# A change to a kernel

A Trainium2 kernel in raw Bass. Each change is traced through the code before it is run; then its result is given, and at the end why.

## The inputs

From the reference program:

~~~python
D_MODEL = 1024
BATCH = 1
SEQ = 512
DEPTH = 1
N_HEADS = 8
HEAD_DIM = 64
ATT_WIDTH = N_HEADS * HEAD_DIM
PATTERNS = ((128, 1), (512, 4), (2048, 16))
SSM_GROUPS = 16
SSM_GROUP_CH = 16
SSM_WIDTH = SSM_GROUPS * SSM_GROUP_CH
SSM_STATE = 64
D_FF = 2048
CONV_W = 3
IN_WIDTH = 3 * ATT_WIDTH + SSM_WIDTH + 2 * D_MODEL
EPS = 1e-6
NEG_INF = -1e30
DEPTH_2 = 2
MIX_WIDTH = D_MODEL
ATTN_HEADS = 8
ATTN_HEAD_DIM = 64
ATTN_DIM = ATTN_HEADS * ATTN_HEAD_DIM
CONV_DIM = D_MODEL // 4
CONV_WIDTH = 3
POOL_WINDOWS = (2, 4, 8, 16)
N_POOL_GROUPS = len(POOL_WINDOWS)
POOL_DIM = D_MODEL // 4
POOL_GD = POOL_DIM // N_POOL_GROUPS
D_FF_2 = 2816
Q_BLOCK = 128
RMS_EPS = 1e-6
SPLIT_SIZES = (ATTN_DIM, ATTN_DIM, ATTN_DIM, CONV_DIM, CONV_DIM, CONV_DIM, POOL_DIM)
IN_PROJ_WIDTH = sum(SPLIT_SIZES)
SPLIT_POINTS = tuple(int(v) for v in np.cumsum(SPLIT_SIZES)[:-1])
_drawn_inputs = setup_inputs
def setup_inputs(seed=0):
    out = dict(first_inputs(seed))
    for name, value in second_inputs(seed + 1).items():
        if name != "x":
            out[name + "_2"] = value
    return out
def setup_inputs(seed=0):
    import zlib
    import numpy as np
    out = dict(_drawn_inputs(seed))
    spreads = {}
    factors = {'g_mix': 8.0,
     'b_gate': 8.0,
     'a_re': 64.0,
     'a_im': 60.408,
     'log_dt': 64.0,
     'b_re': 64.0,
     'b_im': 64.0,
     'c_re': 64.0,
     'c_im': 64.0,
     'b_glu': 8.0,
     'g_ffn': 6.137,
     'b_conv': 8.0}
    for name, (base, spread) in spreads.items():
        noise = np.random.default_rng([zlib.crc32(name.encode()), seed]).standard_normal(out[name].shape)
        drawn = base * np.exp(spread * noise) if base else spread * noise
        out[name] = __import__('jax').numpy.asarray(drawn.astype(out[name].dtype))
    for name, factor in factors.items():
        out[name] = (out[name] * factor).astype(out[name].dtype)
    return out
~~~

## The kernel

This version passes the check below. Parts that the changes do not touch are left out, as marked.

~~~python
from collections import namedtuple
from contextlib import ExitStack
import concourse.bass as bass
from concourse import mybir
F32 = mybir.dt.float32
F32R = mybir.dt.float32r
ALU = mybir.AluOpType
ACT = mybir.ActivationFunctionType
P = 128
T = 512
D = 1024
DC = D // P
# ... lines 13 to 20 left out
STRIDE = 4
# ... lines 22 to 25 left out
IN1, MERGE1, OUT1 = 0, 15, 19
# ... lines 27 to 48 left out
                  ("w_glu", 512), ("pool_w", 256)):
    TABS[_name] = (_at, _n)
    _at += _n
# ... lines 52 to 57 stand in the diff
NORMS = 3 * LAYERS + 1
TWO_PI_1, TWO_PI_2, TWO_PI_3 = 6.28125, 0.0019350051879882812, 3.0199159819567e-07
INV_TWO_PI = 0.15915494309189535
# ... lines 61 to 64 left out
        self.eng, self.sem, self.at, self.calls = eng, sem, 0, 0
# ... lines 66 to 74 left out
def program(nc, d):
    ctx = ExitStack()
    with ctx:
        def sb(name, shape, dt=F32):
            return ctx.enter_context(nc.sbuf_tensor(name, shape, dt))
        def sem(name):
            return ctx.enter_context(nc.semaphore(name))
# ... lines 82 to 85 left out
        u_hi = sb("u_hi", [P, DC, T], F32R)
# ... lines 87 to 98 left out
        mod = sb("mod", [P, 48])
        amp = sb("amp", [P, 16])
# ... lines 101 to 112 left out
        def slot(n, k=1):
            return arena[:, n * T:(n + k) * T]
# ... lines 115 to 136 left out
        a_turned = [slot(8, 4), slot(4, 4)]
# ... lines 138 to 144 left out
        C_grown = in_h("C_grown", 0, [2, SSM_TILES, STRIDE + 1, 32])
        K_small = in_h("K_small", 5, [SSM_TILES, P])
        ada_in_h = in_h("ada_in_h", 5, [6, D])
# ... lines 148 to 152 left out
        ada_in_u = nc.alloc_sbuf_tensor_at("ada_in_u", [P, DC, D], F32, offset=u_at)
# ... lines 154 to 159 left out
        within = f_all[:, 6 * T:8 * T].rearrange("p (i n) -> p i n", i=SSM_TILES)
        B_turn = slot(12, 4).rearrange("p (r i n) -> p r i n", r=2, i=SSM_TILES)
# ... lines 162 to 169 stand in the diff
        gate_sum, shift_sum, gate2_sum = slot(20, 2), slot(18, 4), slot(24, 2)
        x_sq = slots(0, 8)
        banks = [ctx.enter_context(nc.psum_tensor(n, [P, T], F32)) for n in
                 ("unit_bank0", "unit_bank1", "stat_bank", "score0", "score1", "mix0", "mix1", "out_bank")]
        unit_bank, stat_bank, score, mix, out_bank = banks[0:2], banks[2], banks[3:5], banks[5:7], banks[7]
        def columns(bank, first=0, n=TB, width=P):
            return bank.rearrange("p (s w) -> p w s", w=width)[:, 0, first:first + n]
# ... lines 177 to 180 left out
        first_gf_sum, first_root_u = columns(mix[0]), mix[0][:, 0:TB]
        f_run, gf_run, cross_run = score[0][:], score[1][:], mix[0][:]
        first_f_run, first_gf_run = mix[0][:], mix[1][:]
        z_bank = banks[3:7]
        halves = (slice(0, T // 2), slice(T // 2, T))
        half_bank, half_rows = (unit_bank[1], unit_bank[0]), (stat_bank, mix[0])
        sum_bank = (mix[1], *score, unit_bank[0])
        last_sum, root_last = out_bank[:, 0:TB], out_bank[:, TB:2 * TB]
        carry = stat_bank
        x_ux = mix
        group_bank = (*unit_bank, score[1])
        joined_bank = mix[1]
        def last_bank(r):
            return unit_bank[1] if r % 3 == 2 else joined_bank
        def scaled_bank(r):
            return mix[0], (joined_bank if r % 3 == 2 else unit_bank[1])
        consts_loaded = sem("consts_loaded")
# ... lines 198 to 204 stand in the diff
        zeroed = sem("zeroed")
        raw_loaded = [sem(f"raw_loaded{i}") for i in range(2)]
# ... lines 207 to 219 left out
        hi_ready = sem("hi_ready")
        lo_ready = sem("lo_ready")
        unit_done = sem("unit_done")
        taken = [sem(f"taken{i}") for i in range(2)]
# ... lines 224 to 228 left out
        mod_ready = sem("mod_ready")
# ... lines 230 to 234 left out
        ux_ready = sem("ux_ready")
        uhi_ready = sem("uhi_ready")
        u_ready = sem("u_ready")
# ... lines 238 to 244 left out
        B_padded, B_turned, B_ready = sem("B_padded"), sem("B_turned"), sem("B_ready")
# ... lines 246 to 286 left out
        def ffn2(l, s, half=0):
# ... lines 288 to 299 left out
        def _(sp_eng):
            e = sp_eng
            e.dma_start(cols[:], d["cols"]).then_inc(cols_loaded, 16)
            def load(p, s, src, n):
                if not isinstance(p, int) or p > 0:
                    e.wait_ge(lo_ready, 2 * p + s - 1)
                e.dma_start(raw[:, s, 0:n], src).then_inc(raw_loaded[s], 16)
            def load_pairs(p0, w, first, pairs):
                n = w.shape[2]
                with e.Fori(0, pairs) as i:
# ... lines 310 to 318 stand in the diff
            for s in range(2):
                load(0, s, d["w_in"][s], D)
            e.dma_start(third_raw[:], d["w_in"][2]).then_inc(third_loaded, 16)
            load_ada_first(1, second_loaded)
            load(IN1 + 1, 1, d["w_in"][3], D)
# ... lines 324 to 326 left out
            def by_step(ap, n):
                return ap.rearrange("p h (s k) -> p h s k", s=STRIDE)[:, :, n, :]
            load(IN1 + 2, 0, d["w_in"][4], D)
            for s in range(2):
                e.wait_ge(taken[s], 2)
            for m in range(STRIDE):
                for q in range(4):
                    e.dma_start(head_of(us_chunk[32 * m:32 * m + 32], q),
                                by_step(us[32 * q:32 * q + 32], STRIDE - 1 - m)).then_inc(us_chunked, 16)
                if m == 1:
                    load(IN1 + 2, 1, d["w_in"][5], D)
            load_pairs(3, d["w_in"], 6, 5)
            e.wait_ge(k_taken, 2)
            for m in range(STRIDE):
                at = 32 * (STRIDE - 1 - m)
# ... lines 342 to 348 left out
            def load_ada_gate(k, loaded):
                if k >= 4:
                    e.wait_ge(ada_added, loaded + 2 * (k - 3))
                row = k if loaded == 0 else DC + 3 * k + 2
                e.dma_start(ada_gate[:, k % 4, :], d["w_ada_rows"][row]).then_inc(ada_loaded[k], 16)
            def load_ada_shift(k):
# ... lines 355 to 358 left out
                for h in range(2):
                    e.dma_start(ada_shift[k % 3][:, h * D:(h + 1) * D], d["w_ada_rows"][DC + 3 * k + h]).then_inc(
# ... lines 361 to 371 left out
            def load_first(q, w, first):
                for s in range(2):
# ... lines 374 to 377 left out
                    e.dma_start(first_raw[:, s, :], w[first + s]).then_inc(first_loaded[s], 16)
            def turn_heads(l, j):
# ... lines 380 to 384 left out
                for src, out in ((q_st, q_turned), (k_st, k_turned)):
                    for h in range(2):
                        e.dma_start(out[HD * h:HD * h + HD, :], src[HD - HD * h:P - HD * h, :]).then_inc(qk_turned, 16)
# ... lines 388 to 438 left out
        def _(e):
            def split_one(p, s, n):
                e.wait_ge(hi_ready, 2 * p + s + 1)
# ... lines 442 to 470 left out
            e.memset(slot(8, 4), 0.0)
# ... lines 472 to 481 left out
                double(n)
                square_angle()
# ... lines 484 to 490 stand in the diff
            e.sem_inc(turn_ready, 1)
            e.wait_ge(hi_ready, 4)
            e.tensor_tensor(w_lo[:, 1, 0:D], raw[:, 1, 0:D], as32(w_hi[:, 1, 0:D]), ALU.subtract).then_inc(lo_ready, 1)
            split_pairs(IN1 + 2, MERGE1 - IN1 - 2, D)
# ... lines 495 to 512 left out
            def split_next(q, last, n, p):
# ... lines 514 to 522 left out
                for c in range(0 if q == FIRST_OF_NORM else DC - 2):
                    e.wait_ge(uhi_ready, DC * (1 + q) + c + 1)
                    e.wait_ge(u_full, (DC - 2) * (q - 1 if q else 0) + c + 1)
                    e.tensor_tensor(u_lo[:, c, :], u_all[:, c, :], as32(u_hi[:, c, :]),
                                    ALU.subtract).then_inc(u_ready, 1)
# ... lines 528 to 548 left out
        def _(e):
# ... lines 550 to 580 left out
            def group_high(s, c):
                e.matmul(group_bank[s][:], group_weights(s)[0][:, c * P:(c + 1) * P], u_hi[:, c, :], start=c == 0,
                         stop=False)
            def group_rest(s, c, last=False):
                mm = e.matmul(group_bank[s][:], group_weights(s)[0][:, c * P:(c + 1) * P], u_lo[:, c, :], start=False,
                              stop=last)
                if last:
                    mm.then_inc(unit_done, 1)
# ... lines 589 to 623 left out
            def first_units(q, inserts={}):
                def low(c):
                    if c < DC - 2:
                        e.wait_ge(u_ready, DC + (DC - 2) * q + c + 1)
# ... lines 628 to 635 left out
                for c in EIGHT:
                    e.wait_ge(uhi_ready, DC * (1 + q) + c + 1)
# ... lines 638 to 696 left out
            def first_norm():
                def sums():
                    e.wait_ge(cross_ready, 1)
                    token_sums(out_bank, f_acc).then_inc(sums_ready, 1)
                    token_sums(mix[0], gf_acc).then_inc(cross_sums, 1)
                first_units(FIRST_OF_NORM, {3: sums, 4: lambda: spread(1, inv_f, stat_bank),
                                            6: lambda: spread(2, inv_u, mix[1])})
            def norm(r, p):
# ... lines 705 to 707 left out
                token_sums(out_bank, f_sq, first=False).then_inc(sums_ready, 1)
# ... lines 709 to 734 left out
            def mixer2(l):
# ... lines 736 to 746 left out
                def head_pair(j):
# ... lines 748 to 773 left out
                    unit(pm + 2 * j + 1, 1, from_u, from_u_lo, range(DC // 2, DC), first=DC // 2, signal="last", begin=False)
# ... lines 775 to 786 left out
                for m in range(2):
                    e.wait_ge(pool_in, 2 * l + m + 1)
                    e.matmul(score[m][:], pool_w[:, m, :], pooled[:, m, :], start=True, stop=True).then_inc(pool_done, 1)
# ... lines 790 to 794 left out
                with e.Fori(0, DC // 2) as i:
                    unit(pm + MIX2_IN + i, 0, from_h, from_h_lo, EIGHT,
                         before=cat_chunk)
# ... lines 798 to 807 stand in the diff
                for b in range(blocks):
                    mm = e.transpose(bank[:, b * P:(b + 1) * P], ada_row[m][:, b * P:(b + 1) * P], tab("ident"))
                mm.then_inc(mod_turned, 1)
            def sum_rows(bank):
                e.wait_ge(ada_added, 6 * DC)
                for q in range(4):
                    mm = e.matmul(bank[32 * q:32 * q + 32, :], tab("ones", 0, 32), shift_sum[:, q * T:(q + 1) * T],
                                  start=True, stop=True)
                mm.then_inc(ada_used, 1)
            def reduce_ada(bank, added, src, n):
                e.wait_ge(ada_added, added)
                for c in range(n):
                    mm = e.matmul(bank[:, c:c + 1], src[:, c * P:(c + 1) * P], tab("ones", 0, 1), start=True,
# ... lines 821 to 823 left out
            for _ in range(8):
                e.matmul(mix[1][:], cols[:, 0:P], cols[:, 0:T], start=True, stop=True)
            e.wait_ge(cact_ready, 1)
# ... lines 827 to 859 stand in the diff
                    group_low(s, c)
                ada_part(1, 4 + s)
            ada_part(1, 6)
# ... lines 863 to 873 stand in the diff
                if c > 4:
                    both(group_rest, c - 1, u_ready)
            both(group_rest, DC - 1, u_ready, True)
            for c in range(4, DC):
                group_high(2, c)
                group_rest(2, c)
                group_low(2, c, c == DC - 1)
            e.wait_ge(B_padded, 1)
            for n, bank in enumerate((score[0], *mix, out_bank)):
                for m in range(4):
                    t = 4 * n + m
                    mm = e.transpose(bank[:, m * P:(m + 1) * P],
                                     B_grown[:, t // SSM_TILES, t % SSM_TILES, :, :].rearrange("p m c -> p (m c)"),
                                     tab("ident"))
                mm.then_inc(B_turned, 1)
            def inputs():
                e.wait_ge(B_ready, 4)
                e.wait_ge(us_chunked, 16 * 4 * STRIDE)
                for n, bank in enumerate((*score, *mix)):
# ... lines 893 to 907 left out
            def outputs(n):
                e.wait_ge(scan_ready, 2 * n + 2)
                e.wait_ge(within_loaded, 16 * STRIDE)
# ... lines 911 to 1050 left out
        def _(e):
# ... lines 1052 to 1054 left out
            def refill(p, s, n=D):
                if not isinstance(p, int) or p > 0:
                    e.wait_ge(unit_done, 2 * p + s - 1)
                loads = p + 1 if s or (isinstance(p, int) and p == 0) else p
                e.wait_ge(raw_loaded[s], 16 * loads)
                e.activation(w_hi[:, s, 0:n], raw[:, s, 0:n], ACT.Copy).then_inc(hi_ready, 1)
# ... lines 1061 to 1064 left out
            def token_root(out, src):
                e.activation(out, src, ACT.Sqrt, bias=eps[:], scale=1.0 / D).then_inc(root_ready, 1)
            def f_squares(p, s, part, c, g):
# ... lines 1068 to 1071 left out
                if g is not None:
                    e.activation(gf_sq, fc, ACT.Square, scale=g(c)).then_inc(fsq_ready, 1)
# ... lines 1074 to 1076 left out
            def norm(r, p, part, g):
# ... lines 1078 to 1093 left out
                if not ahead:
                    for hf, cs in enumerate(halves):
# ... lines 1096 to 1099 left out
                        e.activation(root_last[:, at], last_sum[:, at], ACT.Sqrt, bias=eps[:],
                                     scale=1.0 / D).then_inc(half_root, 1)
# ... lines 1102 to 1118 left out
                e.activation(gf_sq, last_bank(r)[:], ACT.Square, scale=g(DC - 1)).then_inc(fsq_ready, 1)
                e.activation(f[:, DC - 1, :], last_bank(r)[:], ACT.Copy).then_inc(last_kept, 1)
                for c in range(DC):
                    e.wait_ge(x_ready, DC * r + c + 1)
                    gain = col("norm_g", 2 * r * DC + c)
                    e.activation(u_hi[:, c, :], x[:, c, :], ACT.Identity, scale=gain).then_inc(uhi_ready, 1)
# ... lines 1125 to 1127 left out
                    if c < DC - 2:
                        e.activation(u_all[:, c, :], x[:, c, :], ACT.Identity, scale=gain).then_inc(u_full, 1)
# ... lines 1130 to 1135 left out
            def first_norm(p):
                def high(p, s, c):
# ... lines 1138 to 1141 left out
                    e.activation(uc, xc, ACT.Identity, scale=final_gain[:, bass.ds(c, 1)]).then_inc(uhi_ready, 1)
                def squares(p, s, c):
# ... lines 1144 to 1146 left out
                    e.activation(gf_sq, xc, ACT.Square, scale=col("g_final", c)).then_inc(fsq_ready, 1)
                def pair(i):
                    for s in range(2):
                        refill(p + i + 1, s)
# ... lines 1151 to 1157 left out
                refill(p + 1, 0)
# ... lines 1159 to 1166 left out
                refill(p + 1, 1)
                e.wait_ge(spread_ready, 2)
                e.activation(rstd[:], mix[1][:], ACT.Copy).then_inc(rstd_ready, 1)
# ... lines 1170 to 1175 stand in the diff
                e.activation(u_hi[:, c, :], x_ux[c % 2][:], ACT.Identity, bias=mod[:, c:c + 1]).then_inc(uhi_ready, 1)
            e.wait_ge(cols_loaded, 16)
# ... lines 1178 to 1188 left out
                e.wait_ge(ada_used, used)
                e.activation(ada_row[m], row, ACT.Copy).then_inc(row_ready, 1)
# ... lines 1191 to 1206 stand in the diff
                e.wait_ge(unit_done, s + 1)
                e.activation(us[:, s, :].rearrange("p (s k) -> p s k", s=STRIDE),
                             unit_bank[s].rearrange("p (k s) -> p s k", s=STRIDE), ACT.Copy).then_inc(taken[s], 1)
            def stage_q(bank):
                e.activation(q_st, bank[:], ACT.Copy, scale=-ATT_SCALE).then_inc(taken[0], 1)
            refill(in_pair(0, 1), 0)
            stage_q(group_bank[2])
            for n, bank in enumerate((score[0], *mix, out_bank)):
                e.wait_ge(B_turned, n + 1)
                e.activation(slot(12 + n), bank[:], ACT.Copy).then_inc(B_ready, 1)
            def gate(s, g):
                settled()
                e.activation(gates[:, bass.ds(g, 1), :].rearrange("p a t -> p (a t)"), unit_bank[s][:],
                             ACT.Identity, bias=col("b_gate", g)).then_inc(taken[s], 1)
# ... lines 1221 to 1223 left out
            def heads(j):
                def exps(n):
# ... lines 1226 to 1228 left out
                    e.activation(nsc[:, h, 0:W], nsc[:, h, 0:W], ACT.Exp, bias=stat[:, n:n + 1],
                                 scale=-1.0).then_inc(p_ready, 1)
                def divide(n):
# ... lines 1232 to 1234 left out
                    e.activation(nsc[:, h, 0:W], nsc[:, h, 0:W], ACT.Identity,
                                 scale=stat[:, 16 + n:17 + n]).then_inc(p_scaled, 1)
# ... lines 1237 to 1247 left out
                for n, (p, s) in enumerate(((2, 1), (3, 0), (3, 1), (4, 0))):
# ... lines 1249 to 1254 left out
                    if j == 1 and n in (1, 2):
                        e.wait_ge(k_done, n)
                        e.activation(K_small[0:32, 4 * n - 4:4 * n, :].rearrange("p i n -> p (i n)"),
                                     stat_bank[0:32, :], ACT.Copy).then_inc(k_taken, 1)
# ... lines 1259 to 1276 left out
            for m in range(2):
                e.wait_ge(glu_done, m + 1)
                e.activation(glu_s[:, m, :], score[m][:], ACT.Sigmoid, bias=col("b_glu", m)).then_inc(glu_ready, 1)
            for m in range(2):
                e.wait_ge(yy_ready, m + 1)
                e.activation(h_hi[:, 5 + m, :].rearrange("p (k s) -> p k s", s=STRIDE),
                             ssm_y[:, m, :].rearrange("p (s k) -> p k s", s=STRIDE), ACT.Copy).then_inc(yhi_ready, 1)
# ... lines 1284 to 1321 left out
            e.activation(root_f, square_sum, ACT.Sqrt, bias=eps[:], scale=1.0 / D).then_inc(x1_root, 1)
            e.wait_ge(mod_ready, 3)
            for c in range(DC):
                e.wait_ge(ux_ready, DC + c + 1)
                shift = mod[:, 24 + c:25 + c]
                e.activation(u_hi[:, c, :], ux[:, c % 2, :], ACT.Identity, bias=shift).then_inc(uhi_ready, 1)
                if c < DC - 2:
                    e.activation(u1[:, c, :], ux[:, c % 2, :], ACT.Identity, bias=shift).then_inc(u_full, 1)
            refill(FFN1 + 1, 1)
            e.preload_act_table_set("silu_and_others")
            for half in range(2):
                p0 = FFN1 + half * FFN1_HALF
                def hidden1(i, first=False):
# ... lines 1335 to 1342 left out
                    e.activation(a_pad[:, 2:T + 2], banks[0][:], ACT.Copy).then_inc(first_taken if first else taken[0], 1)
# ... lines 1344 to 1363 left out
            for l in range(LAYERS):
                for s_ffn in range(2):
# ... lines 1366 to 1406 left out
                    for j in range(HEAD_PAIRS):
# ... lines 1408 to 1413 left out
                        def shrunk(h, n, step):
# ... lines 1415 to 1417 left out
                            e.activation(az, az, ACT.Exp, scale=-1.0).then_inc(act_step, 1)
                        def log(h, n, step):
# ... lines 1420 to 1422 left out
                            e.activation(az, az, ACT.Ln, bias=1.0).then_inc(softp_ready, 1)
# ... lines 1424 to 1458 left out
                    for m in range(2):
                        e.wait_ge(pool_done, 2 * l + m + 1)
                        settled()
                        e.activation(h_hi[:, 6 + m, :], score[m][:], ACT.Identity,
                                     scale=col("pool_scale", 2 * l + m)).then_inc(phi_ready, 1)
# ... lines 1464 to 1467 left out
        def _(e):
# ... lines 1469 to 1472 left out
            def passed():
                e.sem_inc(vec_passed, 1)
            def flat(ap):
                return ap.rearrange("p a t -> p (a t)")
            for free in (*taken, o_taken, o2_taken):
                e.sem_inc(free, 1)
# ... lines 1479 to 1485 left out
            e.sem_inc(prep_ready, 1)
# ... lines 1487 to 1531 left out
            b1 = slot(23)[:, 0:P].rearrange("p (i c) -> p i c", c=SSM_CH)
            b2 = slot(24)[:, 0:P].rearrange("p (i c) -> p i c", c=SSM_CH)
            for part, (x1, x2, op) in enumerate(((fre, fim, ALU.subtract), (fim, fre, ALU.add))):
                tt(b1, per_state("b_re"), wide(x1, SSM_CH), ALU.mult)
                tt(b2, per_state("b_im"), wide(x2, SSM_CH), ALU.mult)
                tt(b_bar[:, part, :, :], b1, b2, op)
# ... lines 1538 to 1545 left out
            def power_of_lam(n, m):
                tt(t1, lr_at(n), lr_at(m), ALU.mult)
                tt(t2, li_at(n), li_at(m), ALU.mult)
                tt(lr_at(n + m), t1, t2, ALU.subtract)
                tt(t1, lr_at(n), li_at(m), ALU.mult)
# ... lines 1551 to 1557 stand in the diff
                def power(part):
                    return lam[:, part, :, 0:n][:, :, :, None].broadcast_to([P, SSM_TILES, n, SSM_CH])
                p1, p2 = (arena[:, at * T:at * T + 128 * n].rearrange("p (i m c) -> p i m c", i=SSM_TILES, m=n)
                          for at in scratch)
                for part in parts:
                    tt(p1, many(re), power(part), ALU.mult)
                    tt(p2, many(im), power(1 - part), ALU.mult)
                    for h in range(2):
                        rows, ch = slice(64 * h, 64 * h + 64), slice(SSM_CH * h, SSM_CH * h + SSM_CH)
                        if part and conj:
                            step(e.scalar_tensor_tensor(out[rows, part, :, :, ch], p1[rows], -1.0, p2[rows], ALU.mult,
                                                        ALU.subtract))
                        else:
                            tt(out[rows, part, :, :, ch], p1[rows], p2[rows], ALU.add if part else ALU.subtract)
# ... lines 1572 to 1578 stand in the diff
                    w = src[:, q * T:(q + 1) * T]
                    out = total[:, q * T:(q + 1) * T] if k == DC - 1 else bank[:]
                    if k:
                        e.scalar_tensor_tensor(out, w, c_act[:, k:k + 1], bank[:], ALU.mult, ALU.add).then_inc(ada_added, 1)
                    else:
                        e.tensor_scalar(out, w, c_act[:, 0:1], None, ALU.mult).then_inc(ada_added, 1)
            def take_reduced(m, bank, at, n):
                e.wait_ge(mod_turned, m + 1)
                step(e.tensor_tensor(mod[:, at:at + n], bank[:, 0:n], col("b_ada", at, n), ALU.add))
            def amplify(n, g_name, scale):
                step(e.scalar_tensor_tensor(amp[:, 8 * n:8 * n + 8], mod[:, scale:scale + 8], 1.0,
                                            col(g_name, 0, 8), ALU.add, ALU.mult))
            def take_turned(turned, at, bank):
                e.wait_ge(mod_turned, turned)
                step(e.tensor_tensor(by_row(mod[:, at:at + 16]),
                                     bank.rearrange("p (b q r) -> p q b r", b=TB, q=4)[:, :, :, 0],
                                     by_row(col("b_ada", at, 16)), ALU.add))
            def take_half(half):
                def of_half(ap):
                    return ap.rearrange("p (h q b) -> p h q b", h=2, q=2)[:, half, :, :]
                turned = score[0][:, 0:2 * P].rearrange("p (b t q r) -> p t q b r", b=2, t=2, q=2)[:, :, :, :, 0]
                amplified = score[0][:, 2 * P:2 * P + 8]
                e.wait_ge(mod_turned, half + 1)
                step(e.tensor_tensor(of_half(mod[:, 0:8]), turned[:, 0, :, :], of_half(col("b_ada", 0, 8)), ALU.add))
                step(e.tensor_tensor(of_half(amplified), turned[:, 1, :, :], of_half(scale_bias), ALU.add))
                step(e.tensor_tensor(of_half(amp[:, 0:8]), of_half(amplified), of_half(col("g_mix", 0, 8)), ALU.mult))
                e.sem_inc(mod_ready, 1)
            def modulate(chunks):
                for c in chunks:
                    if c >= 2:
                        e.wait_ge(u_ready, c - 1)
                    e.scalar_tensor_tensor(x_ux[c % 2][:], x[:, c, :], amp[:, c:c + 1], stat_bank[:], ALU.mult,
                                           ALU.mult).then_inc(ux_ready, 1)
                    if c > chunks[0]:
                        shift_lo(c - 1)
                shift_lo(chunks[-1])
            def shift_lo(c):
# ... lines 1616 to 1630 stand in the diff
                tt(t2, im, im, ALU.mult)
                step(e.scalar_tensor_tensor(im, re, 2.0, im, ALU.mult, ALU.mult))
# ... lines 1633 to 1646 left out
            for n in (16, 32):
                double(n, 0, SSM_TILES, slot(23), slot(24))
# ... lines 1649 to 1685 left out
            def bias(j):
                for h in range(2):
                    step(e.tensor_scalar(bias_h[h], tab("dist"), col("slopes", 2 * j + h), None, ALU.mult))
            def heads(j):
# ... lines 1690 to 1703 left out
                def take_probs(n):
# ... lines 1705 to 1708 left out
                    e.tensor_copy(pT(h, b).rearrange("p i t -> p (i t)"), mix[h][:, 0:(b + 1) * P]).then_inc(
# ... lines 1710 to 1719 left out
                for n in range(0, 2 * TB, 2):
# ... lines 1721 to 1732 left out
                    if n >= 4 and j == 0:
                        grow(C_grown, STRIDE + 1, per_state("c_re"), per_state("c_im"), True, (n // 2 - 2,), (4, 6))
                        if n == 6:
                            e.sem_inc(C_ready, 1)
# ... lines 1737 to 1753 left out
            e.wait_ge(y_loaded, 16 * 4 * STRIDE)
# ... lines 1755 to 1761 left out
            for m in range(2):
                e.wait_ge(yhi_ready, m + 1)
                e.tensor_tensor(h_lo[:, 4 + m, :].rearrange("p (k s) -> p k s", s=STRIDE),
                                ssm_y[:, m, :].rearrange("p (s k) -> p k s", s=STRIDE),
                                as32(h_hi[:, 5 + m, :]).rearrange("p (k s) -> p k s", s=STRIDE),
                                ALU.subtract).then_inc(y_split, 1)
            e.wait_ge(y_split, 2)
            for i in range(DC // 2):
                for s in range(2):
# ... lines 1771 to 1774 left out
                    e.wait_ge(unit_done, 2 * p + s + 1)
                    step(e.tensor_tensor(stat_bank[:], score[s][:], g_ssm, ALU.mult))
# ... lines 1777 to 1783 stand in the diff
            take_reduced(2, out_bank, 16, DC)
            def take_update(p, s, c, gate):
                xc = flat(x[:, bass.ds(c, 1), :])
                e.wait_ge(unit_done, 2 * p + s + 1)
                e.scalar_tensor_tensor(xc, unit_bank[s][:], mod[:, bass.ds(gate + c, 1)], xc, ALU.mult,
                                       ALU.add).then_inc(taken[s], 1)
            def last_update(p, gate):
                c = DC - 1
                e.wait_ge(unit_done, 2 * p + 2)
                for cs, done in zip(halves, (x_half_taken, taken[1])):
                    e.scalar_tensor_tensor(x[:, c, cs], unit_bank[1][:, cs], mod[:, gate + c:gate + c + 1], x[:, c, cs],
# ... lines 1795 to 1801 stand in the diff
                                         ALU.add))
                    e.sem_inc(sq_used, 1)
# ... lines 1804 to 1812 left out
            take_turned(4, 24, score[1])
            amplify(1, "g_ffn", 32)
            e.sem_inc(mod_ready, 1)
            e.wait_ge(x1_spread, 1)
            for c in range(DC):
                if c >= 2:
                    e.wait_ge(u_full, c - 1)
                e.scalar_tensor_tensor(ux[:, c % 2, :], x[:, c, :], amp[:, 8 + c:9 + c], stat_bank[:], ALU.mult,
                                       ALU.mult).then_inc(ux_ready, 1)
            for c in range(DC - 2, DC):
                e.wait_ge(uhi_ready, DC + c + 1)
                e.scalar_tensor_tensor(u_lo[:, c, :], ux[:, c % 2, :], mod[:, 24 + c:25 + c], as32(u_hi[:, c, :]), ALU.add,
                                       ALU.subtract).then_inc(u_last, 1)
            step(e.memset(a_pad[:, 0:2], 0.0))
            e.sem_inc(prep_ready, 1)
            for half in range(2):
                p0 = FFN1 + half * FFN1_HALF
                def hidden1(i, first=False):
                    c = HALF1 * half + i
                    if first:
# ... lines 1833 to 1843 left out
                    if first:
                        e.wait_ge(first_done, 2)
                        e.tensor_tensor(ffn_h, score[1][:], ffn_s, ALU.mult).then_inc(first_taken, 1)
# ... lines 1847 to 1852 left out
                if half == 0:
                    hidden1(0, True)
# ... lines 1855 to 1861 stand in the diff
                else:
                    with e.Fori(0, HALF1) as i:
# ... lines 1864 to 1866 left out
            def last_halves(g):
# ... lines 1868 to 1876 left out
                def scale(hf, c, out, done):
# ... lines 1878 to 1896 left out
            def norm(r, p, take, part, g, update):
# ... lines 1898 to 1915 left out
                def chunk(p, s, c, ahead_of_last=0):
                    if ahead_of_last == 1:
                        e.wait_ge(fsq_ready, 2 * (DC * r + c) + 1)
                        cross_of(c, last_bank(r)[:])
                        e.sem_inc(taken[s], 1)
# ... lines 1921 to 1935 left out
                    e.sem_inc(fsq_added, 1)
# ... lines 1937 to 1951 left out
                e.sem_inc(cross_ready, 1)
# ... lines 1953 to 1958 left out
                for c in range(DC - 2, DC):
                    e.wait_ge(uhi_ready, DC * (2 + r) + c + 1)
# ... lines 1961 to 1973 left out
            def first_norm(p):
# ... lines 1975 to 1978 left out
                def chunk(p, s, c, own=True, final=False):
# ... lines 1980 to 1982 left out
                    e.wait_ge(uhi_ready, 2 * DC + c + 1)
                    settled()
                    e.scalar_tensor_tensor(lo, xc, final_gain[:, bass.ds(c, 1)], as32(hi), ALU.mult,
                                           ALU.subtract).then_inc(u_ready if own else u_last, 1)
# ... lines 1987 to 1990 left out
                    e.sem_inc(cross_ready if final else fsq_added, 1)
# ... lines 1992 to 2022 left out
            for l in range(LAYERS):
                def f_out(p0, joined):
# ... lines 2025 to 2028 left out
                    if joined:
# ... lines 2030 to 2033 left out
                        e.sem_inc(taken[1], 1)
                for s_ffn in range(2):
                    r = 3 * l + 2 * s_ffn + 1
                    for half in range(2):
                        p0 = ffn2(l, s_ffn, half)
                        h0 = 16 + 44 * l + 22 * s_ffn + HALF2 * half
                        def hidden(i, first=False):
# ... lines 2041 to 2044 left out
                            g.then_inc(first_taken if first else taken[0], 1)
                            e.wait_ge(done, at + 2)
                            u = e.tensor_tensor(ffn_u, banks[1][:], rstd[:], ALU.mult)
                            u.then_inc(first_taken if first else taken[1], 1)
# ... lines 2049 to 2165 left out
                    e.tensor_tensor(k_st, score[1][:], rstd[:], ALU.mult).then_inc(first_taken, 1)
# ... lines 2167 to 2194 left out
def _layout(a):
# ... lines 2196 to 2207 left out
    def state(v):
        return v.reshape(SSM_TILES, P).T
    def state_ch(v):
        return v.reshape(SSM_TILES, P, SSM_CH).transpose(1, 0, 2).reshape(P, -1)
    parts = {
# ... lines 2213 to 2218 left out
        "inv_head": inv_head.reshape(P, 32).astype(np.float32), "inv_w": (1.0 / windows).astype(np.float32),
# ... lines 2220 to 2222 left out
    out["cols"] = np.concatenate([parts[n] for n in COLS], axis=1)
    tabs = {
        "ident": eye, "after": (row > colm).astype(np.float32), "ones": np.ones((P, P), np.float32),
        "strict": (colm > row).astype(np.float32), "dist": dist, "count": count,
        "w_glu": lead["w_glu"].reshape(2, P, 256).transpose(1, 0, 2).reshape(P, 512),
        "pool_w": a["pool_w_2"].reshape(2, 2, P, 64).transpose(2, 0, 1, 3).reshape(P, 256),
# ... lines 2229 to 2235 stand in the diff
    q0, k0, v0, us0, g0 = 0, 4, 8, 12, 14
    order = [us0, us0 + 1]
# ... lines 2238 to 2243 left out
    up = _tiles(lead["w_up"]).reshape(2, 16, P, D)
    out["w_up"] = up.transpose(1, 0, 2, 3).reshape(32, P, D)
    out["w_down"] = np.concatenate([_tiles(w) for w in lead["w_down"].reshape(2, D, D)])
    gu, dn, in2, out2 = [], [], [], []
    for l in range(LAYERS):
        for s in range(2):
            pair = np.stack([_tiles(a["ffn_w_gate_2"][l, s]), _tiles(a["ffn_w_up_2"][l, s])], axis=1)
            gu.append(pair.reshape(4 * HALF2, P, D))
            dn += [_tiles(w) for w in a["ffn_w_down_2"][l, s].reshape(2, RING, D)]
# ... lines 2253 to 2274 left out
~~~

## The check

Each version is built for the chip and then run in the instruction-level simulator with its race detector on. The run must end, and the outputs must be finite and agree with the reference within bounds. A version can fail by a data race, a semaphore race, a deadlock, NaN or inf, wrong values, a read of memory that it has not written, or a refusal by the build. The simulator fills memory that was never written with NaN and refuses most reads of bytes that still belong to an earlier tile.

## Change 1, to the kernel above

~~~diff
--- before.py
+++ after.py
@@ -52,6 +52,7 @@
 N_TABS = _at
 MASKS = TABS["dist"][0]
 CONV_STEPS = 2
+ADA_PIECES = ((0, 2), (2, 2), (4, 1), (5, 1), (6, 1), (7, 1))
 THIRD_EARLY = 2
 WIDEST_FIRST = (3, 2, 1, 0)
 POOL_SUMS, PE_SUMS = (0, 3, 5), (1, 2, 4, 6)
@@ -162,8 +163,10 @@
         B_grown = slot(8, 4).rearrange("p (r i m c) -> p r i m c", r=2, i=SSM_TILES, m=STRIDE)
         b_bar = slot(25)[:, 0:2 * SSM_TILES * SSM_CH].rearrange("p (r i c) -> p r i c", r=2, i=SSM_TILES)
         ada_in_f = f.rearrange("p (n c) t -> p n (c t)", c=4)
-        ada_first = [[ada_in_u[:, k, :] for k in range(DC)],
-                     [ada_in_h[:, k, :] for k in range(6)] + [slot(16, 2), slot(18, 2)]]
+        ada_pieces = [[ada_in_u[:, k:k + n, :] for k, n in ADA_PIECES],
+                      [ada_in_h[:, k:k + n, :] for k, n in ADA_PIECES[:-2]] + [slot(16, 2)[:, None, :],
+                                                                               slot(18, 2)[:, None, :]]]
+        x_scaled = [slot(1), slot(2)]
         ada_gate = f.rearrange("p (n c) t -> p n (c t)", c=2)
         ada_shift = [ada_late[:], ada_in_f[:, 0, :], ada_in_f[:, 1, :]]
         ada_row = [slot(20)[:, 0:2 * P], slot(20)[:, 2 * P:4 * P], slot(22)]
@@ -198,7 +201,8 @@
         x_loaded = sem("x_loaded")
         cols_loaded, masks_loaded = sem("cols_loaded"), sem("masks_loaded")
         ada_loaded = [sem(f"ada_loaded{i}") for i in range(DC)]
-        second_loaded = [sem(f"second_loaded{i}") for i in range(DC)]
+        second_loaded = [sem(f"second_loaded{i}") for i in range(len(ADA_PIECES))]
+        x_scaled_ready = sem("x_scaled_ready")
         third_loaded = sem("third_loaded")
         x0_sums, x0_root, x0_inverse, x0_spread = (
             sem(n) for n in ("x0_sums", "x0_root", "x0_inverse", "x0_spread"))
@@ -310,9 +314,8 @@
                     for s in range(2):
                         load(p0 + i, s, w[bass.ds(first + 2 * i + s, 1), :, :].rearrange("a p n -> p (a n)"), n)
             def load_ada_first(half, loaded):
-                for k in range(DC):
-                    src = d["w_ada"][k].rearrange("p (t c) -> p t c", t=2)[:, :, half * T:half * T + T]
-                    e.dma_start(ada_first[half][k].rearrange("p (t c) -> p t c", t=2), src).then_inc(loaded[k], 16)
+                for m, (k, n) in enumerate(ADA_PIECES):
+                    e.dma_start(ada_pieces[half][m], d["w_ada"][half][:, k:k + n, :]).then_inc(loaded[m], 16)
             e.dma_start(x[:], d["x"]).then_inc(x_loaded, 16)
             e.dma_start(tabs[:, 0:MASKS], d["tabs"][:, 0:MASKS]).then_inc(masks_loaded, 16)
             load_ada_first(0, ada_loaded)
@@ -484,7 +487,6 @@
             split_pair(IN1, D)
             e.wait_ge(hi_ready, 3)
             e.tensor_tensor(third_lo[:], third_raw[:], as32(third_hi[:]), ALU.subtract).then_inc(lo_ready, 1)
-            e.wait_ge(B_padded, 1)
             for n in (4, 8):
                 double(n)
                 square_angle()
@@ -798,10 +800,12 @@
                     unit(pm + MIX2_IN + i, 1, from_h, from_h_lo, EIGHT)
                 norm(3 * l + 2, ffn2(l, 1) + 1)
             def ada_part(half, k):
-                e.wait_ge((second_loaded if half else ada_loaded)[k], 16)
+                m = max(n for n, (first, _) in enumerate(ADA_PIECES) if first <= k)
+                e.wait_ge((second_loaded if half else ada_loaded)[m], 16)
+                src = ada_pieces[half][m][:, k - ADA_PIECES[m][0], :]
                 for q in range(4):
                     mm = e.matmul(out_bank[32 * q:32 * q + 32, 0:2 * P], c_act[:, k:k + 1].broadcast_to([P, 32]),
-                                  ada_first[half][k][:, 2 * P * q:2 * P * (q + 1)], start=k == 0, stop=k == DC - 1)
+                                  src[:, 2 * P * q:2 * P * (q + 1)], start=k == 0, stop=k == DC - 1)
                 mm.then_inc(ada_used, 1)
             def turn_ada(m, bank, blocks):
                 e.wait_ge(row_ready, m + 1)
@@ -827,33 +831,42 @@
             e.wait_ge(masks_loaded, 16)
             for k in EIGHT:
                 ada_part(0, k)
-                if k == 3:
+                if k == 4:
                     e.wait_ge(x_added, 1)
                     token_sums(score[1], x_sq[:, 0, :]).then_inc(x0_sums, 1)
-                elif k == 5:
+                elif k == 6:
                     e.wait_ge(x0_inverse, 1)
                     for b in range(TB):
                         mm = e.matmul(stat_bank[:, b * P:(b + 1) * P], inv_x[:, b:b + 1].broadcast_to([P, P]),
                                       tab("ident"), start=True, stop=True)
                     mm.then_inc(x0_spread, 1)
-                else:
+                elif k < 4:
                     keep_warm(2)
             turn_ada(0, score[0], 2)
             keep_warm(12, out_bank)
-            for s in range(2):
-                e.wait_ge(hi_ready, s + 1)
-                e.wait_ge(taken[s], 1)
             def both(product, c, ready=None, last=False):
                 if ready is not None:
                     e.wait_ge(ready, c + 1)
                 for s in range(2):
                     product(s, c, last) if last else product(s, c)
+            for s in range(2):
+                e.wait_ge(hi_ready, s + 1)
+                e.wait_ge(taken[s], 1)
+                if s == 0:
+                    e.wait_ge(uhi_ready, 1)
+                group_high(s, 0)
+            for c in range(1, 4):
+                both(group_high, c, uhi_ready)
+                both(group_rest, c - 1, u_ready)
+                if c > 1:
+                    ada_part(1, c - 2)
+            both(group_rest, 3, u_ready)
+            e.wait_ge(hi_ready, 3)
             for c in range(4):
-                both(group_high, c, uhi_ready)
-                if c:
-                    both(group_rest, c - 1, u_ready)
-                ada_part(1, c)
-            both(group_rest, 3, u_ready)
+                group_high(2, c)
+                group_rest(2, c)
+                if c % 2:
+                    ada_part(1, 2 + c // 2)
             for s in range(2):
                 e.wait_ge(lo_ready, s + 1)
                 for c in range(4):
@@ -863,11 +876,8 @@
             ada_part(1, 7)
             e.wait_ge(lo_ready, 3)
             for c in range(4):
-                group_high(2, c)
-                group_rest(2, c)
                 group_low(2, c)
-                if c == 0:
-                    turn_ada(1, score[0], 2)
+            turn_ada(1, score[0], 2)
             for c in range(4, DC):
                 both(group_high, c, uhi_ready)
                 both(group_low, c)
@@ -1170,6 +1180,11 @@
             def post_gain(r):
                 table, at = (cols, COLS["norm_g"][0]) if r % 3 == 2 else (half_g, 0)
                 return lambda c: table[:, bass.ds(at + (2 * r - 1) * DC + c, 1)]
+            def shifted_first(half, c):
+                e.wait_ge(mod_ready, half + 1)
+                e.wait_ge(x_scaled_ready, half + 1)
+                e.activation(u_hi[:, c, :], x_scaled[half], ACT.Identity, bias=mod[:, c:c + 1],
+                             scale=amp[:, c:c + 1]).then_inc(uhi_ready, 1)
             def shifted(half, c):
                 e.wait_ge(mod_ready, half + 1)
                 e.wait_ge(ux_ready, c + 1)
@@ -1191,16 +1206,17 @@
             e.wait_ge(x0_sums, 1)
             e.activation(root_x, columns(score[1]), ACT.Sqrt, bias=eps[:], scale=1.0 / D).then_inc(x0_root, 1)
             take_row(DC, 0, out_bank[:, 0:2 * P])
-            for s in range(2):
-                refill(IN1, s)
-            for s in range(2):
-                shifted(0, s)
+            refill(IN1, 0)
+            shifted_first(0, 0)
+            refill(IN1, 1)
+            shifted(0, 1)
             e.wait_ge(third_loaded, 16)
             e.activation(third_hi[:], third_raw[:], ACT.Copy).then_inc(hi_ready, 1)
             for c in range(2, 4):
                 shifted(0, c)
             take_row(2 * DC, 1, out_bank[:, 0:2 * P])
-            for c in range(4, DC):
+            shifted_first(1, 4)
+            for c in range(5, DC):
                 shifted(1, c)
             refill(IN1 + 1, 1)
             for s in range(2):
@@ -1551,7 +1567,6 @@
                 tt(t2, li_at(n), lr_at(m), ALU.mult)
                 tt(li_at(n + m), t1, t2, ALU.add)
             power_of_lam(1, 1)
-            power_of_lam(1, 2)
             def grow(out, n, re, im, conj, parts=(0, 1), scratch=(21, 23)):
                 def many(ap):
                     return ap[:, :, None, :].broadcast_to([P, SSM_TILES, n, SSM_CH])
@@ -1572,7 +1587,7 @@
             def by_row(ap):
                 return ap.rearrange("p (q b) -> p q b", b=TB)
             def add_ada(k, loaded, added, src, halves, total):
-                e.wait_ge(ada_loaded[k], loaded)
+                e.wait_ge(ada_loaded[k], loaded + (16 if k < len(ADA_PIECES) else 0))
                 if k:
                     e.wait_ge(ada_added, added + len(halves) * k)
                 for q, bank in enumerate(halves):
@@ -1616,15 +1631,21 @@
                 e.wait_ge(uhi_ready, c + 1)
                 e.scalar_tensor_tensor(u_lo[:, c, :], x_ux[c % 2][:], mod[:, c:c + 1], as32(u_hi[:, c, :]), ALU.add,
                                        ALU.subtract).then_inc(u_ready, 1)
+            def scale_first(half, c):
+                e.tensor_tensor(x_scaled[half], x[:, c, :], stat_bank[:], ALU.mult).then_inc(x_scaled_ready, 1)
+            e.wait_ge(x0_spread, 1)
+            scale_first(0, 0)
             take_half(0)
-            e.wait_ge(x0_spread, 1)
             modulate(range(4))
+            scale_first(1, 4)
+            power_of_lam(1, 2)
             power_of_lam(2, 2)
             e.wait_ge(zeroed, 1)
-            grow(B_grown, STRIDE, b_bar[:, 0, :, :], b_bar[:, 1, :, :], False)
-            e.sem_inc(B_padded, 1)
+            grow(B_grown, STRIDE, b_bar[:, 0, :, :], b_bar[:, 1, :, :], False, parts=(0,))
             take_half(1)
             modulate(range(4, DC))
+            grow(B_grown, STRIDE, b_bar[:, 0, :, :], b_bar[:, 1, :, :], False, parts=(1,))
+            e.sem_inc(B_padded, 1)
             zr, zi = angle[:, 0, :], angle[:, 1, :]
             def squared(re, im):
                 tt(t1, re, re, ALU.mult)
@@ -1777,7 +1798,7 @@
                     e.tensor_tensor(slot(25), unit_bank[s][:], g_att, ALU.mult).then_inc(taken[s], 1)
                     e.wait_ge(taken[s], p + 2)
                     e.tensor_tensor(out_bank[:], stat_bank[:], slot(25), ALU.add).then_inc(merged_ready, 1)
-                    add_ada(c, 32, 0, ada_gate[:, c % 4, :], mix, gate_sum)
+                    add_ada(c, 16, 0, ada_gate[:, c % 4, :], mix, gate_sum)
                     e.wait_ge(mhi_ready, c + 1)
                     e.tensor_tensor(flat(u_lo[:, bass.ds(c, 1), :]), out_bank[:],
                                     as32(flat(u_hi[:, bass.ds(c, 1), :])), ALU.subtract).then_inc(m_ready, 1)
@@ -1795,7 +1816,7 @@
                                            ALU.mult, ALU.add).then_inc(done, 1)
             step(e.memset(stat_bank[:], 0.0))
             for k in range(DC):
-                add_ada(k, 64, 2 * DC, ada_shift[k % 3], (*score, *mix), shift_sum)
+                add_ada(k, 48, 2 * DC, ada_shift[k % 3], (*score, *mix), shift_sum)
                 if k:
                     e.wait_ge(sq_ready, k)
                     step(e.tensor_tensor(x_acc if k == DC - 1 else stat_bank[:], stat_bank[:], sq[:, (k - 1) % 2, :],
@@ -1855,7 +1876,7 @@
                 if half == 0:
                     for i in range(1, HALF1):
                         for k in range(2 * i - 2, 2 * i if i <= DC // 2 else 2 * i - 2):
-                            add_ada(k, 80, 6 * DC, ada_gate[:, k % 4, :], mix, gate2_sum)
+                            add_ada(k, 64, 6 * DC, ada_gate[:, k % 4, :], mix, gate2_sum)
                         hidden1(i)
                     take_reduced(4, out_bank, 40, DC)
                     gated_update(p0 + HALF1, 40)
@@ -2229,7 +2250,7 @@
     }
     out["tabs"] = np.concatenate([tabs[n] for n in TABS], axis=1)
     w_ada = lead["w_ada"].reshape(DC, P, 6 * D)
-    out["w_ada"] = w_ada[:, :, :2 * D]
+    out["w_ada"] = w_ada[:, :, :2 * D].reshape(DC, P, 2, 2, T).transpose(3, 1, 0, 2, 4).reshape(2, P, DC, D)
     rest = w_ada[:, :, 3 * D:].reshape(DC, P, 3, D).transpose(0, 2, 1, 3).reshape(3 * DC, P, D)
     out["w_ada_rows"] = np.concatenate([w_ada[:, :, 2 * D:3 * D], rest])
     w_in = _tiles(lead["w_in"])
~~~

### Trace

1. Hunks, in order.
- `ADA_PIECES`: six pieces (0,2) (2,2) (4,1) (5,1) (6,1) (7,1).
- `ada_pieces` replaces `ada_first`; `x_scaled = [slot(1), slot(2)]` is new.
- `second_loaded` has six entries; `x_scaled_ready` is new.
- `load_ada_first`: one DMA per piece.
- GpSimd: `wait_ge(B_padded, 1)` leaves the place before `double(4)`, `double(8)`.
- PE `ada_part`: indexed by piece.
- PE: `x0_sums` goes to k == 4 and the spread to k == 6; groups 0, 1, 2 reordered over unit_bank and score[1].
- PE: `turn_ada(1, score[0], 2)` after the low products of group 2.
- ACT: `shifted_first`; order of refills changed.
- DVE: `power_of_lam(1, 2)` moved; `add_ada` thresholds; `scale_first`; `grow` of B split by part, `B_padded` later.
- Host: `w_ada` relaid.

2. Layout. The old load put `w[k, p, t*1024 + half*512 + c]` at column `t*512 + c`. The new host line reshapes to (k, p, t, half, c) and transposes by (3,1,0,2,4) to (half, p, k, t, c), then [2, P, 8, 1024]. Same value, same column. Source `[:, k:k+n, :]` is [P, n, 1024]. The destinations are `ada_in_u[:, k:k+n, :]`, `ada_in_h[:, k:k+n, :]` for rows 0 to 5 (its shape is `[6, D]`), and slot(16,2), slot(18,2), 1024 wide with an inserted dim of 1. Shapes match.

3. Piece index. k = 0,1 give m = 0; 2,3 give 1; 4, 5, 6, 7 give 2, 3, 4, 5. `k - ADA_PIECES[m][0]` is 0 or 1 and within n. Each piece semaphore receives 16 and PE waits for 16.

4. Do later totals on `ada_loaded[k]` still add up? For k < 6: first 16, gate 16 makes 32, the two shift halves make 64, second gate 80. Waits are 16+16, 48+16, 64+16. For k = 6, 7 no first load exists: 16, 48, 64, and the added term is 0. All three calls match at both ends. Missing one of them would have hung or read early; none is missed.

5. Who owns slots 1 and 2 when `scale_first(0, 0)` writes? `x_sq = slots(0, 8)` covers them. PE waits `x_added` at k = 4, sums only `x_sq[:, 0, :]`, and signals `x0_spread` after k = 6. DVE waits `x0_spread` before `scale_first`. The additions that read slots 1 and 2 precede `x_added`, as the single remaining chunk shows. The write is ordered behind them. `scale_first` has one PSUM input (stat_bank) and one SBUF input, legal on DVE. Later writers of slots 1 and 2, and whether GpSimd uses them, stand in omitted lines.

6. ACT read. `shifted_first(0, 0)` waits `mod_ready` 1 and `x_scaled_ready` 1. `take_half(0)` writes `mod[0:4]` and `amp[0:4]` through `step` before `mod_ready`. For c = 4, `mod_ready` 2 covers the second half and `x_scaled_ready` 2 covers slot(2). The scale and bias are [P,1] operands, which ACTIVATE takes. The result is x·stat·amp + mod, the same quantity with another rounding order. `shift_lo` still subtracts the actual `u_hi` from x_ux + mod, so u_lo absorbs the difference.

7. Does the ux ring still count? `modulate(range(4))` still writes c = 0 in mix[0] and increments `ux_ready`, so `shifted(0, 1)` waiting for 2 is right. mix[0] is rewritten at c = 2 after `u_ready` 1, which is `shift_lo(0)` done; ACT no longer reads it at c = 0. At c = 4 the write to mix[0] waits `u_ready` 3, and c = 6 waits 5. `shift_lo(1)` waits `uhi_ready` 2, behind ACT's read of mix[1]. No two engines meet in one of these banks.

8. Can `u_hi` overwrite `ada_in_u` still being read? `mod_ready` 1 follows `mod_turned` 1, which follows `row_ready` 1, which needs `ada_used` 8, that is all of `ada_part(0, *)`. Closed.

9. PE order. ACT gives hi 1, uhi 1, hi 2, uhi 2, hi 3, uhi 3, uhi 4. PE asks hi 1, uhi 1, hi 2, then uhi 2 with u_ready 1, uhi 3 with u_ready 2, uhi 4 with u_ready 3, u_ready 4, hi 3. None of ACT's or DVE's steps up to there waits for these products. `ada_part(1, k)` comes as 0, 1 (at c = 2, 3), 2, 3 (in group 2), then 4, 5, 6, 7: each once, start on 0, stop on 7, nothing else in out_bank between. `ada_used` reaches 16.

10. Group 2 now begins in score[1] before `lo_ready` 3. score[1] held the x0 sums. ACT reads them for `root_x` before the third conversion whose `hi_ready` 3 PE awaits, and ACT is strict FIFO per the Trainium skill's TensorE page; the `x0_root` completion also leads to `x0_inverse`, already awaited at k == 6. The bank is free. Group 2 products: high, rest for c 0..3, low for c 0..3, then all three for 4..7; start only at high c = 0.

11. `turn_ada(1, score[0], 2)` waits `row_ready` 2. ACT produces it after `ada_used` 16, reached before `lo_ready` 3 is asked. GpSimd gives `lo_ready` 3 after hi 3 without needing B_padded. DVE's `take_half(1)` waits `mod_turned` 2 after part 0 of grow, which needs only `zeroed`. `take_half(0)` had finished with score[0], since uhi 1 depends on `mod_ready` 1. No cycle.

12. Split grow. lam 3 is now formed just before `power_of_lam(2, 2)` and before the first grow; everything printed between old and new place is definitions, `scale_first`, `take_half(0)` and `modulate`, none of which reads lam. Part 0 and part 1 write separate `out[..., part, ...]`; scratch is slots 21 and 23, b_bar slot 25. ACT's `ada_row` is in slots 20 and 22. `B_padded` follows both parts, and PE's transposes wait for it; that also puts their writes to score[0] and mix behind `modulate(4..7)`.

13. Removed GpSimd wait. Does `double(4)`/`double(8)` share lam, slot 21, 23, 25 or B_grown with grow? Its body and scratch are omitted. The printed loop before it already runs `double(n)` and `square_angle()` with no printed wait on B. DVE's own use of `angle` comes after the second grow; any `turn_ready` wait there is omitted. The printed lines show no shared bytes, but cannot exclude them.

14. Capacity: the change adds aliases only, and semaphores fall by one (two fewer second_loaded, one more). Nothing to refuse.

15. Weighing: counts, layout, banks and ordering close. The riskiest new access is the DVE write of `x_scaled[0]` over x_sq, closed by `e.wait_ge(x0_spread, 1)` before `scale_first(0, 0)`. The residual risk is a data race from the removed `B_padded` wait, or from unseen users of slots 1 and 2. The forecast is a pass.

Verdict before the run: it passes the check (chance of passing: 80 in 100).

### Result

The version failed with a data race.

~~~text
RaceCondition: Single-core race (core 0)
READ(mix0) without proper synchronization with prior op WRITE(mix0) which is DVE instruction #59, but this READ is only synchronized with DVE instructions through #58.
Prior Instruction I-11413 : DVE TensorScalarPtr out=[dt.float32@mix0_set:[[512, 128], [1, 512]]] in=[dt.float32@x_set:[[4096, 128], [1, 512]], dt.float32@amp_set:[[16, 128], [1, 1]], dt.float32@stat_bank_set:[[512, 128], [1, 512]]] op0=AluOpType.mult reverse0=False op1=AluOpType.mult reverse1=False apply_transpose=False is_tensor_scalar_addr=False is_scalar_tensor_tensor=True is_tensor_tensor_scan=False negate_second_output=False  update:S[ux_ready]++1
Current Instruction I-11416 : DVE TensorScalarPtr wait:S[uhi_ready]>=1 out=[dt.float32r@u_lo_set:[[4096, 128], [1, 512]]] in=[dt.float32@mix0_set:[[512, 128], [1, 512]], dt.float32@mod_set:[[48, 128], [1, 1]], dt.float32@u_hi_set:[[4096, 128], [1, 512]]] op0=AluOpType.add reverse0=False op1=AluOpType.subtract reverse1=False apply_transpose=False is_tensor_scalar_addr=False is_scalar_tensor_tensor=True is_tensor_tensor_scan=False negate_second_output=False  update:S[u_ready]++1
~~~

## Trying a fix

The message sets DVE's read of mix0 in `shift_lo(0)`, waiting `uhi_ready` 1, against DVE #59, the c = 0 write in `modulate`, which increments `ux_ready`. The read is ordered only through #58. Formerly ACT's `shifted(0, 0)` waited `ux_ready` 1 before giving `uhi_ready` 1, so that count also proved the mix0 write complete. The change's `shifted_first(0, 0)` waits only `mod_ready` 1 and `x_scaled_ready` 1; its `uhi_ready` says nothing of mix0. The same slip stands at c = 4: `uhi_ready` 5 no longer implies `ux_ready` 5. The repair must order each read after its own chunk's write. A wait for `ux_ready` c + 1 in `shift_lo` does so at both places; putting it in `shifted_first` would tie ACT again to the bank write that the change avoids.

~~~diff
--- before.py
+++ after.py
@@ -1629,4 +1629,5 @@
                 shift_lo(chunks[-1])
             def shift_lo(c):
+                e.wait_ge(ux_ready, c + 1)
                 e.wait_ge(uhi_ready, c + 1)
                 e.scalar_tensor_tensor(u_lo[:, c, :], x_ux[c % 2][:], mod[:, c:c + 1], as32(u_hi[:, c, :]), ALU.add,
~~~

Chunk c is the (c + 1)th increment of `ux_ready`, and DVE issues it before `shift_lo(c)`, so the wait completes without another engine and cannot close a cycle. Chunk c + 1 may increment early, but only after the counted ones in the same queue, as with ACT's existing waits. Totals stay unchanged. The remaining risk is a fault this race hid, likely in left-out users of slots 1 and 2 or GpSimd's work freed from `B_padded`. A pass is more likely. Chance of passing: 77 in 100.

The patched version passed the check.

The run confirms that ordering `shift_lo` behind `ux_ready` clears the race; the patched version was not run on a chip. The patch cures the fault and keeps ACT's early start from `x_scaled`. DVE gives up only reading mix before its own product completes. For chunks other than 0 and 4, ACT's wait in `shifted` already gave this order. Chunk 4, which no message reported, is mended by the same line. The forecast's risk in left-out lines was a guess.

## Why change 1 failed

A wait on a semaphore raised by compute proves only that the work which raised it is done, together with what that work had waited for and its engine's earlier compute; and the check does not take program order on DVE alone as completion. Before the change, ACT's wait in `shifted` protected the read. The Trainium skill's VectorE page agrees that a same-engine read after write needs a semaphore. It also measures that one intervening DVE op removes the stale read, and another product stands between: harm on a chip is unlikely, not excluded.

The trace in hindsight. Step 7 went wrong. It recorded that "ACT no longer reads it at c = 0" and used this only to clear the overwrite of mix[0] at c = 2. It never asked what then ordered DVE's own write of mix[0] before `shift_lo(0)` reads it.

The printed code showed the gap: `shifted` has `e.wait_ge(ux_ready, c + 1)`, `shifted_first` has none, and the product in `modulate` is a bare `.then_inc(ux_ready, 1)` outside `step`. Step 6 listed the waits of `shifted_first` and even named the read of x_ux in `shift_lo`, but weighed only its rounding.

Step 15's claim that "ordering close" was false for c = 0 and c = 4. The `B_padded` wait whose removal step 15 feared is still absent from the patched version, and the check raised nothing there.

To carry over. When a change makes another engine signal without waiting for a producer's semaphore, find every wait on that signal and check whether it was also what ordered a later access to that producer's result, the producer's own accesses included.
